# A change to a kernel

A Trainium2 kernel in raw Bass. Each change is traced through the code before it is run; then its result is given, and at the end why.

## The inputs

From the reference program:

~~~python
D_MODEL = 1024
BATCH = 1
SEQ = 512
DEPTH = 2
CTX_LEN = 256
GRID_W = 64
HEAD_DIM = 64
N_HEADS = D_MODEL // HEAD_DIM
CONV_CH = D_MODEL // 2
FOURIER_CH = D_MODEL // 2
FOURIER_GROUP = 64
CONV_WIDTH = 3
WIN_ROWS = 8
WIN_COLS = 16
D_FF = 4 * D_MODEL
N_MOD = 6
EPS = 1e-6
N_META = 16
BLOCK = 128
META_PAD = BLOCK - N_META
ROPE_THETA = 10000.0
NORM_EPS = 1e-6
NEG_INF = -1e30
SWA_HEADS = D_MODEL // (2 * HEAD_DIM)
SWA_KV_HEADS = SWA_HEADS // 4
SWA_GROUP = SWA_HEADS // SWA_KV_HEADS
SWA_WINDOW = 128
SWA_WIDTH = SWA_HEADS * HEAD_DIM
SWA_KV_WIDTH = SWA_KV_HEADS * HEAD_DIM
CONV_CHANNELS = D_MODEL // 2
CONV_WIDTH_2 = 31
CONV_LN_EPS = 1e-5
SB_HEADS = D_MODEL // HEAD_DIM
SB_WIDTH = SB_HEADS * HEAD_DIM
AB_SPLITS = (SWA_WIDTH, SWA_KV_WIDTH, SWA_KV_WIDTH, SWA_WIDTH, 2 * CONV_CHANNELS, CONV_CHANNELS)
AB_IN = sum(AB_SPLITS)
AB_MIX = SWA_WIDTH + CONV_CHANNELS
SB_SPLITS = (SB_WIDTH, SB_WIDTH, SB_WIDTH, SB_WIDTH)
SB_IN = sum(SB_SPLITS)
def setup_inputs(seed=0):
    out = dict(first_inputs(seed))
    for name, value in second_inputs(seed + 1).items():
        if name != "x":
            out[name + "_2"] = value
    return out
def setup_inputs(seed=0):
    import zlib
    import numpy as np
    out = dict(_drawn_inputs(seed))
    spreads = {}
    factors = {'norm_mix_g': 3.977,
     'norm_mlp_g': 17.908,
     'na_q_g': 200.0,
     'na_k_g': 200.0,
     'na_rpb': 200.0,
     'ab_sinks_2': 200.0,
     'ab_conv_ln_b_2': 200.0,
     'meta_tokens_2': 5.068,
     'ab_pre_norm_2': 40.083,
     'ab_conv_b_2': 64.0,
     'ab_conv_ln_g_2': 64.0,
     'ab_post_norm_2': 64.0,
     'sb_pre_norm_2': 56.862,
     'sb_post_norm_2': 64.0,
     'ctx': 6.788,
     'c_ctx': 6.223,
     'na_w_qkv': 5.338,
     'na_w_out': 5.375}
    for name, (base, spread) in spreads.items():
        noise = np.random.default_rng([zlib.crc32(name.encode()), seed]).standard_normal(out[name].shape)
        drawn = base * np.exp(spread * noise) if base else spread * noise
        out[name] = __import__('jax').numpy.asarray(drawn.astype(out[name].dtype))
    for name, factor in factors.items():
        out[name] = (out[name] * factor).astype(out[name].dtype)
    return out
~~~

## The kernel

This version passes the check below. Parts that the changes do not touch are left out, as marked.

~~~python
from contextlib import ExitStack
import numpy as np
import concourse.bass as bass
from concourse import mybir
F32 = mybir.dt.float32
F32R = mybir.dt.float32r
ALU = mybir.AluOpType
ACT = mybir.ActivationFunctionType
AX_X = mybir.AxisListType.X
P = 128
D = 1024
KT_D = D // P
NX = 512
NC = 256
NM = 16
N1 = NX + NC
N2 = NX + NM
HD = 64
HEADS = D // HD
GRID_W, GRID_R = 64, NX // 64
# ... lines 21 to 24 left out
TAPS = 31
# ... lines 26 to 29 left out
TW = 1024
SW = 776
RPB_R, RPB_C = 15, 31
RPB_PAD = 32
# ... lines 34 to 39 stand in the diff
    if layer == 1:
        return []
    tiles = [(q, kk) for q in ada_quads(c) for kk in range(4)]
    first = i if c else i - 1
    return tiles[2 * first:2 * first + 2] if first >= 0 else []
ADA_TURN = 1
def ada_after_in1(i):
    tiles = [(4 + q, kk) for q in range(8) for kk in range(4)]
    if i < 2:
        return tiles[0:4 * i]
# ... lines 50 to 57 stand in the diff
            t(("ada", 0, 4 * q + kk))
    for i in range(6):
        t(("dft", i))
# ... lines 61 to 70 left out
    for layer in range(2):
# ... lines 72 to 101 left out
        t(("out4", m))
# ... lines 103 to 108 stand in the diff
def _groups():
    g = GROUPS.append
# ... lines 111 to 122 stand in the diff
        if i == 8:
            g(("adat", 0, 1))
# ... lines 125 to 192 left out
GROUP = {key: i for i, key in enumerate(GROUPS)}
# ... lines 194 to 197 left out
NH = (NX + NM) // 2
VEC = {}
def _vec():
    at = 0
# ... lines 202 to 204 left out
        VEC[name] = (at, n)
        at += n
    return at
NVEC = _vec()
CON = {}
# ... lines 210 to 216 stand in the diff
NCON = _con()
NA_BASE = [0, 8, 24, 32]
NA_KIND = [0, 1, 1, 2]
NA_WIDE = [16, 8, 0]
NA_VT = [(0, 1), (6, 7), (7, 8), (2, 3)]
def build(nc, stream, xT, ctxT, metaT, vecs, consts, d64, ropes, rpb, out):
    with ExitStack() as ctx:
        def sb(name, shape, dt=F32, scope=ctx):
            return scope.enter_context(nc.sbuf_tensor(name, shape, dt))
        def sem(name):
            return ctx.enter_context(nc.semaphore(name))
        def sems(name, n):
            return [sem(f"{name}{i}") for i in range(n)]
        XT = sb("XT", [P, KT_D, N1])
        raw = sb("raw", [P, 4, TW])
        WH = sb("WH", [P, 4, TW], F32R)
        WL = sb("WL", [P, 4, TW], F32R)
        S = sb("S", [P, 4 * SW])
# ... lines 235 to 245 stand in the diff
        def v(name, j=None, n=1):
            at, width = VEC[name]
            return vec[:, at:at + width] if j is None else vec[:, at + j:at + j + n]
        def c_(name):
            at, width = CON[name]
# ... lines 251 to 264 stand in the diff
            OH2 = sb("OH2", [P, KT_D, NX], F32R, s)
            KT1 = sb("KT1", [P, KT_D, N1], F32, s)
# ... lines 267 to 313 left out
        def pair(g):
            q, kind = g % 4, GROUPS[g][0]
            flat = ps[:, 2 * q:2 * q + 2, :].rearrange("p b n -> p (b n)")
            half2 = kind in ("in3", "rot", "lnsum", "pw", "out3", "k4")
            return flat[:, 512 - N2 // 2:512 + N2 // 2] if half2 else flat
        def ada_rows(layer, s):
            return (ada_rows0[:, s, :], FT[:, s, 0:512])[layer]
# ... lines 321 to 337 left out
        half = TAPS // 2 + 1
# ... lines 339 to 348 left out
        SB_LOWER = range(TILE["q4", 1] + 3, TILE["g4", KT_D - 1] + 4)
# ... lines 350 to 365 left out
        def sem(name):
            return ctx.enter_context(nc.semaphore(name))
        def sems(name, n):
            return [sem(f"{name}{i}") for i in range(n)]
        raw_loaded = sems("raw_loaded", 4)
# ... lines 371 to 386 stand in the diff
        rstd_done = sem("rstd_done")
# ... lines 388 to 451 left out
        ones_set = sem("ones_set")
# ... lines 453 to 458 stand in the diff
        NORM_MOD = [(0, 0), (0, 3), (1, 0), (1, 3), None, None]
        X_GROUP = [None, lambda j: GROUP["out1", j], lambda j: GROUP["down", 0, CHUNKS - 1, j],
                   lambda j: GROUP["out2", j], lambda j: GROUP["down", 1, CHUNKS - 1, j], None]
# ... lines 462 to 465 left out
        ROOT, RSTD = small[:, 16:22], small[:, 24:30]
# ... lines 467 to 475 left out
        def mod_col(layer, sec, j, e):
            at = 2 * (KT_D * sec + j) + e
            return mod[layer][:, at:at + 1]
        MLP_N = [N1, NX]
        MLP_H = [(HH1, HL1), (HH3, HL3)]
        MLP_T = [2 * 14, 2 * 8]
        MLP_G = [2 * 14, 2 * 12]
# ... lines 483 to 497 left out
        def last_group(n):
# ... lines 499 to 501 left out
            if kind == "down":
# ... lines 503 to 510 stand in the diff
                return GROUP["qk1", i + 8 * (kind == "k1")]
            return GROUP[TILES[n]]
        block = ctx.enter_context(nc.Block())
# ... lines 514 to 526 stand in the diff
                    sp.wait_ge(bias_done, 3 * (h - 1))
                for r in range(8):
                    at = RPB_PAD + h * RPB_R * RPB_C + r * RPB_C - 16
# ... lines 530 to 536 stand in the diff
            for w in range(4):
                for t in range(6):
                    g = GROUP["v1", w, t]
                    sp.wait_ge(ps_free[g % 4], turn(g) + 1)
            for t in range(3):
                sp.dma_start(V1s[0:64, t, :], V1[64:128, t, :]).then_inc(v_shift, 16)
                sp.dma_start(V1s[64:128, t, :], V1[0:64, t + 1, :]).then_inc(v_shift, 16)
            for h in range(2, HEADS):
# ... lines 545 to 551 stand in the diff
                    sp.wait_ge(x_done_odd, m // 2 + 1)
                else:
                    sp.wait_ge(x_done, KT_D + m // 2 + 1)
                sp.dma_start(out[m * P:(m + 1) * P, :], XT[:, m, 0:NX]).then_inc(stored, 16)
# ... lines 556 to 566 stand in the diff
                    pool.wait_ge(post_t, KT_D * layer + m + 1)
                    nc.gpsimd.tensor_tensor(XT[:, m, 0:n], XT[:, m, 0:n], y[:, m, 0:n], ALU.add).then_inc(x_done, 1)
            def mask_bias(h, kinds):
# ... lines 570 to 573 left out
                for a in kinds:
                    at = 16 - NA_WIDE[a]
                    nc.gpsimd.tensor_tensor(NA_MASKED[h % 2][:, :, a, :], NA_BIAS[h % 2][:, :, at:at + 32],
                                            mask[:, a:a + 1, :].broadcast_to([P, 8, 32]), ALU.add).then_inc(bias_done, 1)
            def rotate(i):
                g = GROUP["rot", i]
                pool.wait_ge(ps_full[g % 4], turn(g) + 1)
                t, dst = (S0, S1)[i % 2][:, 0:N2], KR[:, 0, :] if i == 0 else QR[:, i - 1, :]
                pool.wait_ge(rope_in, 16)
                nc.gpsimd.tensor_tensor(t, t, rope[:, 0, :], ALU.mult).then_inc(rope_cos, 1)
# ... lines 584 to 595 stand in the diff
                    mask_bias(k // 4 + 1, [k % 4])
                pool.wait_ge(r_done, k + 1)
# ... lines 598 to 616 stand in the diff
                pool.wait_ge(r_done, NS + k + 1)
# ... lines 618 to 650 stand in the diff
                nc.scalar.activation(WH[:, slot, :], raw[:, slot, :], ACT.Copy).then_inc(hi_done[slot], 1)
            def ahead(n, q=None, st=0, sg=0):
                if n + AHEAD < NT:
                    upper(n + AHEAD, q, st, sg)
            def full(g, q=None, sg=0):
                act.wait_ge(ps_full[g % 4], turn(g, q, sg) + 1)
            def free(g, q=None, sg=0):
# ... lines 658 to 670 stand in the diff
                    ins = nc.scalar.activation(ROOT[0:rows, a:b], pair(g)[0:rows, a:b], ACT.Sqrt, bias=c_("eps")[0:rows])
                ins.then_inc(ps_free[g % 4], 1)
            def square(r, j):
                n = NORM_N[r]
                wait_x(act, r, j)
                if j >= 3:
# ... lines 677 to 688 stand in the diff
                    t = (S0, S1)[j % 2]
                    if NORM_MOD[r] is None:
                        nc.scalar.activation(hh[:, j, 0:n], t[:, 0:n], ACT.Copy).then_inc(h_hi, 1)
                        continue
                    layer, sec = NORM_MOD[r]
                    if n > NX:
                        nc.scalar.activation(hh[:, j, NX:n], t[:, NX:n], ACT.Identity, bias=mod_col(layer, sec, j, 1))
                    o, i = hh[:, j, 0:NX], t[:, 0:NX]
# ... lines 697 to 703 stand in the diff
                if i < 4:
                    full(g)
                    nc.scalar.activation(FT[:, i, :], pair(g)[:, 0:N1], ACT.Copy).then_inc(ps_free[g % 4], 1)
                elif i % 3 == 1:
# ... lines 708 to 713 left out
                    nc.scalar.activation(S0[:, 0:N1], pair(g)[:, 0:N1], ACT.Copy).then_inc(ps_free[g % 4], 1)
# ... lines 715 to 989 left out
            def sb_side(j):
# ... lines 991 to 1002 left out
                else:
                    at = NH * (kind == "k1")
# ... lines 1005 to 1027 left out
        def _(dve):
            def full(g, q=None, sg=0):
# ... lines 1030 to 1050 stand in the diff
                full(g, q, MLP_G[0])
# ... lines 1052 to 1068 stand in the diff
                if j >= 2:
                    dve.wait_ge(sq_used, 7 * r + j - 1)
                nc.vector.tensor_tensor(S2[:, 0:n], S2[:, 0:n], (S0, S1)[j % 2][:, 0:n], ALU.add).then_inc(sq_used, 1)
# ... lines 1072 to 1076 left out
            def norm(r):
                n = NORM_N[r]
                hh, hl = NORM_H[r]
                if r:
# ... lines 1081 to 1093 stand in the diff
                    if NORM_MOD[r] is None:
                        nc.vector.tensor_tensor(hl[:, j, 0:n], t[:, 0:n], hh[:, j, 0:n].bitcast(F32), ALU.subtract)\
                          .then_inc(h_ready, 1)
                        return
                    if n > NX:
                        nc.vector.scalar_tensor_tensor(hl[:, j, NX:n], t[:, NX:n], mod_col(layer, sec, j, 1),
                                                       hh[:, j, NX:n].bitcast(F32), ALU.add, ALU.subtract)
                    o, i, h = hl[:, j, 0:NX], t[:, 0:NX], hh[:, j, 0:NX]
                    if r == 2:
                        o, i, h = na_order(o), grid(i), na_order(h)
                    nc.vector.scalar_tensor_tensor(o, i, mod_col(layer, sec, j, 0), h.bitcast(F32), ALU.add,
                                                   ALU.subtract).then_inc(h_ready, 1)
# ... lines 1106 to 1111 stand in the diff
                        nc.vector.scalar_tensor_tensor(t[:, 0:n], XT[:, j, 0:n], v(NORM_G[r], j), pair(g)[:, 0:n],
                                                       ALU.mult, ALU.mult).then_inc(tn_done, 1)
                    else:
                        if n > NX:
                            nc.vector.scalar_tensor_tensor(t[:, NX:n], XT[:, j, NX:n], amul[:, 2 * j + 1:2 * j + 2],
# ... lines 1117 to 1123 stand in the diff
                nc.vector.sem_inc(ps_free[g % 4], 1)
            def x_update(g, m, layer, sec, n, q=None, sg=0, order=False):
                full(g, q, sg)
# ... lines 1127 to 1134 left out
            def mixer_out(kind, layer, r, n, order=False):
                for m in range(KT_D):
                    x_update(GROUP[kind, m], m, layer, 2, n, order=order)
# ... lines 1138 to 1151 stand in the diff
            for i in range(16):
                g = GROUP["in1", i]
                j = (i - 4) // 3
                if i >= 4 and i % 3 == 2:
# ... lines 1156 to 1163 left out
                    nc.vector.sem_inc(ps_free[g % 4], 1)
# ... lines 1165 to 1378 left out
                nc.vector.tensor_tensor(s, s, c_("swamask")[0:q, 0:w], ALU.add).then_inc(s_biased, 1)
# ... lines 1380 to 1459 left out
                nc.vector.tensor_tensor(s, s, c_("sbmask"), ALU.add).then_inc(s_biased, 1)
# ... lines 1461 to 1481 left out
            def sb_side(j):
# ... lines 1483 to 1492 left out
                else:
                    at = NH * (kind == "k1")
# ... lines 1495 to 1498 left out
            def sb_lower(j):
# ... lines 1500 to 1502 left out
                elif kind != "k1" and m + 1 < KT_D:
                    n = TILE["q4" if kind == "q" else "k4", m + 1] + 3
# ... lines 1505 to 1511 stand in the diff
                if j < NB // 2:
# ... lines 1513 to 1525 left out
            post(1)
# ... lines 1527 to 1533 stand in the diff
            def parts(slot, h):
                return ((WH[:, slot, :], h[0]), (WH[:, slot, :], h[1]), (WL[:, slot, :], h[0]))
# ... lines 1536 to 1539 left out
            def project(g, tile, h, n, depth=KT_D, width=P, col=0, ready=None, q=None, st=0, sg=0):
                weights(tile, q, st)
                empty(g, q, sg)
                for k in range(depth):
                    if ready is not None:
                        ready(k)
                    for i, (w, x) in enumerate(parts(tile % 4, h)):
                        lhs = w[:, k * width + col:k * width + col + P]
                        first, last = k == 0 and i == 0, k == depth - 1 and i == 2
# ... lines 1549 to 1559 stand in the diff
                            for w in ws:
                                for cols in column_parts(n):
                                    ins = nc.tensor.matmul(pair(g)[:, cols], w[:, tile % 4, k * P:(k + 1) * P], x[:, k, cols],
                                                           start=(k == 0 and x is h[0] and w is WH),
                                                           stop=(k == KT_D - 1 and x is h[1]))
                            if k == KT_D - 1 and x is h[1]:
                                ins.then_inc(ps_full[g % 4], 1)
            def plain(g, lhs, rhs, n):
                empty(g)
# ... lines 1569 to 1610 stand in the diff
                    empty(g, q, MLP_G[0])
# ... lines 1612 to 1623 stand in the diff
# ... lines 1624 to 1627 left out
                for t in range((n + P - 1) // P):
                    g = GROUP[kind, w, t]
                    at = min(t * P, n - P)
                    empty(g)
                    for k in range(KT_D):
                        for i, (x, rhs) in enumerate(((h[0], WH), (h[0], WL), (h[1], WH))):
                            nc_last = k == KT_D - 1 and i == 2
                            ins = nc.tensor.matmul(pair(g)[:, 0:256], x[:, k, at:at + P],
# ... lines 1636 to 1660 stand in the diff
            for t in range(6):
# ... lines 1662 to 1666 left out
                ins.then_inc(ps_full[g % 4], 1)
# ... lines 1668 to 1677 left out
                tile = TILE["dft", i]
# ... lines 1679 to 1692 left out
            def mixed(k):
                if k < 4:
                    pe.wait_ge(mix_ready, k + 1)
                else:
                    g = GROUP["dft2", k - 4]
                    pe.wait_ge(ps_free[g % 4], turn(g) + 1)
# ... lines 1699 to 1701 left out
            def mlp_up(layer, c, q):
                r = 1 + 2 * layer
                for i in range(4):
                    if c == 0 and i < 2:
                        if i == 0:
                            project_two([(GROUP["up", layer, 0, j], TILE["up", layer, 0, j], MLP_N[layer]) for j in range(2)],
                                        MLP_H[layer], r)
                    else:
# ... lines 1710 to 1716 stand in the diff
                    pe.wait_ge(hid_ready, count if q is None else count + 8 * q)
# ... lines 1718 to 1825 left out
                        ins = nc.tensor.transpose(pair(g)[0:w, t * P:(t + 1) * P], S1[:, t * P:t * P + w], c_("ident"))
# ... lines 1827 to 1861 left out
                    nc.tensor.transpose(bank[:, i * P:(i + 1) * P], p[:, i * P:(i + 1) * P], c_("ident"))
                nc.tensor.transpose(bank[0:NM, w:w + q], p[0:q, w:w + NM], c_("ident")[0:q, 0:q]).then_inc(pt_full, 1)
# ... lines 1864 to 1949 left out
                    nc.tensor.transpose(ps[:, 4 + e, i * P:(i + 1) * P], a[:, i * P:(i + 1) * P], c_("ident"))
                nc.tensor.transpose(sb_meta(k), a[:, w + NM - P:w + NM], c_("ident")).then_inc(pt_full, 1)
# ... lines 1952 to 1979 left out
def shape_constants():
    f = np.float32
# ... lines 1982 to 1988 stand in the diff
# ... lines 1989 to 1993 left out
    for kind, t in ((0, 0), (1, 1), (2, 3)):
# ... lines 1995 to 2004 left out
    d64 = np.concatenate([np.kron(np.eye(2), np.cos(a)), np.kron(np.eye(2), np.sin(a))], 1) * HD ** -0.5
    half = HD // 2
# ... lines 2007 to 2010 left out
    dft = np.zeros((6, P, TW))
    for n, tiles, first in ((NX, 4, 0), (NC, 2, 4)):
        t = n - 1 - np.arange(n)
        a = 2 * np.pi * (np.outer(t, t) % n) / n
        both = np.concatenate([np.cos(a), -np.sin(a)], 1) * n ** -0.5
# ... lines 2016 to 2021 left out
    consts, d64, ropes, dft = shape_constants()
# ... lines 2023 to 2027 left out
        kind, i = key[0], key[-1]
# ... lines 2029 to 2039 left out
        if kind in ("q1", "k1", "v1"):
# ... lines 2041 to 2045 left out
        if kind in ("q4", "k4", "v4", "g4"):
# ... lines 2047 to 2051 left out
        return np.repeat(col(x), 2, axis=1)
# ... lines 2053 to 2063 left out
        "sinks": np.tile(a["ab_sinks_2"][0][None, :], (P, 1)),
    }
    arrays = {
        "stream": np.stack([tile(key) for key in TILES]),
# ... lines 2068 to 2080 left out
~~~

## The check

Each version is built for the chip and then run in the instruction-level simulator with its race detector on. The run must end, and the outputs must be finite and agree with the reference within bounds. A version can fail by a data race, a semaphore race, a deadlock, NaN or inf, wrong values, a read of memory that it has not written, or a refusal by the build. The simulator fills memory that was never written with NaN and refuses most reads of bytes that still belong to an earlier tile. The race detector takes semaphore waits and drains, with what follows from them, as order. Queue order serves between TensorE's matmuls and transposes, except in the row-tile case below; on another engine it does not order a compute instruction's write after an earlier compute instruction's read, whatever the distance. It also counts as data races, when nothing orders them, two engines on one PSUM bank and 32-partition quadrant, reads included; two matmuls from different row tiles of one tiling mode into one bank and quadrant; and two Pool instructions in which different Q7 cores both read or both write the same 16 partitions, the cores being counted from each operand's start partition. A wait on an engine's compute instruction covers its earlier compute instructions. Most reads of SBUF or PSUM bytes last written under another tensor's name are refused, padding included.

## Change 1, to the kernel above

~~~diff
--- before.py
+++ after.py
@@ -34,6 +34,7 @@
 WIDE = 48
 TILES = []
 ADA_FIRST = 16
+FIRST_QUADS = (0, 2, 1, 3)
 def ada_quads(c):
     return [3 * (c // 2)] if c % 2 == 0 else [3 * (c // 2) + 1, 3 * (c // 2) + 2]
 def ada_after_up(layer, c, i):
@@ -50,8 +51,9 @@
     return tiles[2 * i:2 * i + 2]
 def _order():
     t = TILES.append
-    for m in range(ADA_FIRST):
-        t(("ada", 0, m))
+    for q in FIRST_QUADS:
+        for kk in range(4):
+            t(("ada", 0, 4 * q + kk))
     for i in range(16):
         t(("in1", i))
         for q, kk in ada_after_in1(i):
@@ -103,6 +105,10 @@
 _order()
 TILE = {key: i for i, key in enumerate(TILES)}
 NT = len(TILES)
+def is_ada(n):
+    return TILES[n][0] == "ada"
+def rounded(n):
+    return sum(m % 4 == n % 4 and not is_ada(m) for m in range(n + 1))
 IN1_COLS = [12, 13, 14, 15] + [x for j in range(4) for x in (j, 4 + j, 8 + j)]
 IN3_COLS = [x for j in range(4) for x in (14 + j, 10 + j)] + [4, 0, 1, 2, 3, 5, 6, 7, 8, 9, 18, 19, 20, 21]
 GROUPS = []
@@ -111,12 +117,12 @@
     def norm(r):
         g(("normc", r))
         g(("norm", r))
-    for q in range(4):
-        g(("adaq", 0, q))
+    g(("adaf", 0))
     norm(0)
-    g(("adat", 0, 0))
     for i in range(16):
         g(("in1", i))
+        if i == 1:
+            g(("adaf", 1))
         for q, kk in ada_after_in1(i):
             if kk == 0:
                 g(("adaq", 0, q))
@@ -210,7 +216,7 @@
 def _con():
     at = 0
     for name, n in (("ident", P), ("mean", P), ("lnmean", P), ("headmean", P), ("rot", P), ("namask", 96),
-                    ("swamask", 2 * P), ("sbmask", P), ("eps", 1), ("lneps", 1), ("meta", 1)):
+                    ("swamask", 2 * P), ("sbmask", P), ("eps", 1), ("lneps", 1), ("meta", 1), ("sel", 2)):
         CON[name] = (at, n)
         at += n
     return at
@@ -235,11 +241,8 @@
         vec = sb("vec", [P, NVEC])
         con = sb("con", [P, NCON])
         mod = [sb(f"mod{i}", [P, 96]) for i in range(2)]
-        ada_sum = sb("ada_sum", [P, 32])
         amul = sb("amul", [P, 16])
         sig_c = sb("sig_c", [P, 16])
-        cond = sb("cond", [P, 16])
-        cond4 = sb("cond4", [P, KT_D, 4], F32R)
         small = sb("small", [P, 32])
         qg8 = sb("qg8", [P, 1])
         S0, S1, S2, S3 = (S[:, i * SW:(i + 1) * SW] for i in range(4))
@@ -251,14 +254,21 @@
             return con[:, at:at + width]
         with ExitStack() as s:
             HH1 = sb("HH1", [P, KT_D, N1], F32R, s)
+            with ExitStack() as s2:
+                sb("below_first_rows", [P, 4, N1], F32, s2)
+                first_rows = sb("first_rows", [P, 4, 512], F32, s2)
             HL1 = sb("HL1", [P, KT_D, N1], F32R, s)
+            with ExitStack() as s2:
+                ADA0 = sb("ADA0", [P, ADA_FIRST, TW], F32, s2)
             GH1 = sb("GH1", [P, KT_D, N1], F32R, s)
             with ExitStack() as s2:
                 sb("below_rows", [P, 4, N1], F32, s2)
                 ada_rows0 = sb("ada_rows0", [P, 4, 512], F32, s2)
             GL1 = sb("GL1", [P, KT_D, N1], F32R, s)
             FT = sb("FT", [P, 4, N1], F32, s)
+            sb("beside_ada", [P, ADA_FIRST * TW - 2 * KT_D * N1 - 4 * N1], F32, s)
             D64 = sb("D64", [P, 2 * P], F32, s)
+            cond = sb("cond", [P, KT_D, 32], F32, s)
         with ExitStack() as s:
             with ExitStack() as s2:
                 QT1 = sb("QT1", [P, KT_D, NX], F32, s2)
@@ -371,16 +381,17 @@
         hi_done = sems("hi_done", 4)
         lo_done = sems("lo_done", 4)
         dft_used = sem("dft_used")
-        ada_added = sem("ada_added")
-        ada_used = sem("ada_used")
+        ada_in = sems("ada_in", 4)
+        ada_rowed = sem("ada_rowed")
+        ada_copied = sem("ada_copied")
         ps_full = sems("ps_full", 4)
         ps_free = sems("ps_free", 4)
         const_in = sem("const_in")
+        d64_in = sem("d64_in")
         x_in = sem("x_in")
         cond_sig = sem("cond_sig")
+        cond_zero = sem("cond_zero")
         cond_mul = sem("cond_mul")
-        cond_hi = sem("cond_hi")
-        cond_lo = sem("cond_lo")
         amul_done = sem("amul_done")
         sq_done = sem("sq_done")
         sq_used = sem("sq_used")
@@ -453,6 +464,8 @@
         stored = sem("stored")
         def turn(index, q=None, step=0):
             return index // 4 if q is None else index // 4 + (step // 4) * q
+        def tile_turn(n, q=None, step=0):
+            return turn(n - ADA_FIRST, q, step)
         NORM_N = [N1, N1, N1, NX, N2, N2]
         NORM_H = [(HH1, HL1), (HH1, HL1), (HH2, HL2), (HH3, HL3), (HH4, HL4), (HH5, HL5)]
         NORM_G = ["gmix0", "gmlp0", "gmix1", "gmlp1", "pre3", "pre4"]
@@ -503,8 +516,6 @@
                 return GROUP[TILES[n][:3] + (2 * i + 1,)]
             if kind == "pw":
                 return GROUP["pw", 2 * i + 1]
-            if kind == "ada":
-                return GROUP["adaq", TILES[n][1], i // 4]
             if kind == "dft":
                 return GROUP["dft2", 3]
             if kind in ("q1", "k1"):
@@ -514,13 +525,22 @@
         @block.sync
         def _(sp):
             rows = stream.rearrange("t p n -> (t p) n")
-            for slot in range(4):
-                sp.dma_start(raw[:, slot, :], stream[slot]).then_inc(raw_loaded[slot], 16)
+            def load_first(slot):
+                sp.dma_start(raw[:, slot, :], stream[ADA_FIRST + slot]).then_inc(raw_loaded[slot], 16)
+            def load_ada(i):
+                sp.dma_start(ADA0[:, 4 * i:4 * i + 4, :], stream[4 * i:4 * i + 4].rearrange("t p n -> p t n"))\
+                  .then_inc(ada_in[i], 16)
+            load_first(0)
+            load_first(1)
+            for i in range(4):
+                load_ada(i)
+            load_first(2)
+            load_first(3)
             def load_tiles(first, last):
-                with sp.Fori(first // 4, last // 4) as i:
+                with sp.Fori((first - ADA_FIRST) // 4, (last - ADA_FIRST) // 4) as i:
                     for slot in range(4):
                         sp.wait_ge(lo_done[slot], i)
-                        sp.dma_start(raw[:, slot, :], rows[bass.ds(4 * P * i + P * slot, P), :])\
+                        sp.dma_start(raw[:, slot, :], rows[bass.ds(4 * P * i + P * (ADA_FIRST + slot), P), :])\
                           .then_inc(raw_loaded[slot], 16)
             def load_bias(h):
                 if h >= 2:
@@ -530,7 +550,7 @@
                     src = bass.AP(rpb.tensor, at, [[1, 16], [RPB_C, 8], [1, WIDE]])
                     sp.dma_start(NA_BIAS[h % 2][r:P:8], src).then_inc(bias_in[h % 2], 16)
             before_bias = (TILE["out2", 0] + 3 + 3) // 4 * 4
-            load_tiles(4, before_bias)
+            load_tiles(ADA_FIRST + 4, before_bias)
             sp.wait_ge(qk_done, 16)
             load_bias(0)
             load_bias(1)
@@ -545,7 +565,7 @@
                 load_bias(h)
             load_tiles(before_bias, NT)
             for n in range(NT // 4 * 4, NT):
-                sp.wait_ge(lo_done[n % 4], n // 4)
+                sp.wait_ge(lo_done[n % 4], tile_turn(n))
                 sp.dma_start(raw[:, n % 4, :], stream[n]).then_inc(raw_loaded[n % 4], 16)
             for m in range(KT_D):
                 if m % 2:
@@ -556,11 +576,13 @@
             sp.wait_ge(stored, 16 * KT_D)
         @block.gpsimd
         def _(pool):
-            def split(slot, count):
-                pool.wait_ge(hi_done[slot], count)
+            def split(n):
+                if is_ada(n):
+                    return
+                slot = n % 4
+                pool.wait_ge(hi_done[slot], rounded(n))
                 nc.gpsimd.tensor_tensor(WL[:, slot, :], raw[:, slot, :], WH[:, slot, :].bitcast(F32),
                                         ALU.subtract).then_inc(lo_done[slot], 1)
-            first = ADA_FIRST // 4
             def post_add(layer):
                 n, y = ((N2, Y3), (NX, Y5))[layer]
                 for m in range(0, KT_D, 1 + layer):
@@ -584,12 +606,11 @@
                 pool.wait_ge(ps_free[g % 4], turn(g) + 1)
                 pool.wait_ge(rope_cos, i + 1)
                 nc.gpsimd.tensor_tensor(dst, dst, t, ALU.add).then_inc(rope_done, 1)
-            def split_tiles(i0, i1):
-                with pool.Fori(i0, i1) as i:
-                    for slot in range(4):
-                        split(slot, i + 1 - first)
-            attention = (TILE["out2", 0] + 3) // 4
-            split_tiles(first, attention)
+            def split_tiles(first, last):
+                for n in range(first, last):
+                    split(n)
+            attention = (TILE["out2", 0] + 3) // 4 * 4
+            split_tiles(ADA_FIRST, attention)
             mask_bias(0, range(3))
             for k in range(NS):
                 if k % 4 < 3 and k // 4 + 1 < HEADS:
@@ -598,19 +619,13 @@
                 p = NA_P[k % 3]
                 r = small[:, 10 + k % 2:11 + k % 2]
                 nc.gpsimd.tensor_tensor(p, p, r.broadcast_to([P, 512]), ALU.mult).then_inc(p_norm, 1)
-            sinks = (TILE["out3", 0] + 3) // 4
-            rotation = TILE["in3", 12] // 4
-            split_tiles(attention, rotation)
-            n = 4 * rotation
+            sinks = (TILE["out3", 0] + 3) // 4 * 4
+            n = attention
             for i in range(5):
-                while n <= TILE["in3", 12 + i]:
-                    split(n % 4, n // 4 + 1 - first)
-                    n += 1
+                split_tiles(n, TILE["in3", 12 + i] + 1)
+                n = TILE["in3", 12 + i] + 1
                 rotate(i)
-            while n % 4:
-                split(n % 4, n // 4 + 1 - first)
-                n += 1
-            split_tiles(n // 4, sinks)
+            split_tiles(n, sinks)
             for k in range(SS):
                 b, h = SWA_STEPS[k]
                 q, n = P if b < 4 else NM, SWA_FULL[b] * P + NM
@@ -618,33 +633,27 @@
                 p = SWA_P[k % 3][0:q, 0:n]
                 r = small[0:q, 10 + k % 2:11 + k % 2]
                 nc.gpsimd.tensor_tensor(p, p, r.broadcast_to([q, n]), ALU.mult).then_inc(p_norm, 1)
-            between = (TILE["out3", KT_D - 1] + 4) // 4
+            between = (TILE["out3", KT_D - 1] + 4) // 4 * 4
             split_tiles(sinks, between)
             post_add(0)
-            split_tiles(between, SB_LOWER[0] // 4)
-            for n in range(SB_LOWER[0] // 4 * 4, SB_LOWER[0]):
-                split(n % 4, n // 4 + 1 - first)
-            for n in range(SB_LOWER[-1] + 1, NT):
-                split(n % 4, n // 4 + 1 - first)
+            split_tiles(between, SB_LOWER[0])
+            split_tiles(SB_LOWER[-1] + 1, NT)
             post_add(1)
         @block.scalar
         def _(act):
             AHEAD = 3
             def upper(n, q=None, st=0, sg=0):
+                if is_ada(n):
+                    return
                 slot = n % 4
-                act.wait_ge(raw_loaded[slot], 16 * turn(n, q, st) + 16)
-                if n >= 4:
-                    kind, layer, i = TILES[n - 4][0], TILES[n - 4][1], TILES[n - 4][-1]
-                    if n - 4 < ADA_FIRST:
-                        pass
-                    elif kind == "dft" and i < 5:
+                act.wait_ge(raw_loaded[slot], 16 * tile_turn(n, q, st) + 16)
+                if not is_ada(n - 4):
+                    kind, i = TILES[n - 4][0], TILES[n - 4][-1]
+                    if kind == "dft" and i < 5:
                         act.wait_ge(dft_used, i + 1)
                     elif kind == "g4" or kind in ("q4", "k4") and i:
                         last = ("g", i) if kind == "g4" else ("q" if kind == "q4" else "k1", i - 1)
                         act.wait_ge(side_full, SIDE_AT[last] + 1)
-                    elif kind == "ada" and i % 4 < 3:
-                        count = 3 * (i // 4 - 4 if layer == 0 else i // 4 + 8) + i % 4 + 1
-                        act.wait_ge(ada_used, count if q is None else count + 9 * q)
                     else:
                         g = last_group(n - 4)
                         act.wait_ge(ps_full[g % 4], turn(g, q, sg) + 1)
@@ -658,13 +667,14 @@
                 act.wait_ge(ps_free[g % 4], turn(g, q, sg) + 1)
             act.dma_start(vec[:], vecs).then_inc(const_in, 16)
             act.dma_start(con[:], consts).then_inc(const_in, 16)
-            act.dma_start(D64[:], d64).then_inc(const_in, 16)
             act.dma_start(XT[:, :, 0:NX], xT.rearrange("(j p) n -> p j n", p=P)).then_inc(x_in, 16)
             act.dma_start(XT[:, :, NX:N1], ctxT.rearrange("(j p) n -> p j n", p=P)).then_inc(x_in, 16)
-            act.wait_ge(const_in, 48)
+            act.dma_start(D64[:], d64).then_inc(d64_in, 16)
+            act.wait_ge(const_in, 32)
             nc.scalar.activation(sig_c[:], v("cond"), ACT.Sigmoid).then_inc(cond_sig, 1)
-            act.wait_ge(cond_mul, 1)
-            nc.scalar.activation(cond4[:, :, 0:2], cond[:].rearrange("p (k c) -> p k c", c=2), ACT.Copy).then_inc(cond_hi, 1)
+            nc.scalar.activation(ROOT[:, 0:1], c_("eps"), ACT.Sqrt)
+            upper(ADA_FIRST)
+            upper(ADA_FIRST + 1)
             def root(g, n):
                 full(g)
                 for rows, a, b in token_parts(n):
@@ -677,12 +687,11 @@
                     act.wait_ge(sq_used, 7 * r + j - 2)
                 dst = (S0, S1)[j % 2] if j else S2
                 nc.scalar.activation(dst[:, 0:n], XT[:, j, 0:n], ACT.Square).then_inc(sq_done, 1)
-            def norm(r, squared=0, after_squares=lambda: None):
+            def norm(r, squared=0):
                 n = NORM_N[r]
                 hh = NORM_H[r][0]
                 for j in range(squared, KT_D):
                     square(r, j)
-                after_squares()
                 root(GROUP["normc", r], n)
                 for j in range(KT_D):
                     act.wait_ge(tn_done, KT_D * r + j + 1)
@@ -697,7 +706,8 @@
                     if r == 2:
                         o, i = na_order(o), grid(i)
                     nc.scalar.activation(o, i, ACT.Identity, bias=mod_col(layer, sec, j, 0)).then_inc(h_hi, 1)
-            norm(0, after_squares=lambda: [upper(n) for n in range(ADA_FIRST, ADA_FIRST + AHEAD)])
+            norm(0)
+            upper(ADA_FIRST + 2)
             for i in range(16):
                 ahead(TILE["in1", i])
                 g = GROUP["in1", i]
@@ -1030,21 +1040,18 @@
                 dve.wait_ge(ps_full[g % 4], turn(g, q, sg) + 1)
             def free(g, q=None, sg=0):
                 dve.wait_ge(ps_free[g % 4], turn(g, q, sg) + 1)
+            nc.vector.memset(cond[:], 0.0).then_inc(cond_zero, 1)
             dve.wait_ge(cond_sig, 1)
-            nc.vector.tensor_tensor(cond[:], sig_c[:], v("cond"), ALU.mult).then_inc(cond_mul, 1)
-            dve.wait_ge(cond_hi, 1)
-            nc.vector.tensor_tensor(cond4[:, :, 2:4], cond[:].rearrange("p (k c) -> p k c", c=2),
-                                    cond4[:, :, 0:2].bitcast(F32), ALU.subtract).then_inc(cond_lo, 1)
+            two = [x.rearrange("p (k c) -> p k c", c=2) for x in (sig_c[:], v("cond"))]
+            dve.wait_ge(cond_zero, 1)
+            nc.vector.tensor_tensor(cond[:, :, 0:2], two[0], two[1], ALU.mult).then_inc(cond_mul, 1)
             nc.vector.tensor_scalar(qg8[:], v("qg"), HD ** -0.5, None, ALU.mult).then_inc(qg_done, 1)
             def ada_quad(layer, quad, q=None):
                 g = GROUP["adaq", layer, quad]
-                first = layer == 0 and quad < 4
-                r = 2 if first else 4
                 full(g, q, MLP_G[0])
-                nc.vector.tensor_scalar(ada_rows(layer, quad % (4 - layer))[0:r], pair(g)[0:r, 0:512], 1.0, None, ALU.mult)\
+                nc.vector.tensor_scalar(ada_rows(layer, quad % (4 - layer)), pair(g)[:, 0:512], 1.0, None, ALU.mult)\
                   .then_inc(ps_free[g % 4], 1)
-                if first:
-                    nc.vector.sem_inc(lo_done[3], 1)
+                nc.vector.sem_inc(lo_done[TILE["ada", layer, 4 * quad + 3] % 4], 1)
             def ada_cols(layer, batch, q=None):
                 g = GROUP["adat", layer, batch]
                 w = 8 * (4 - layer)
@@ -1052,17 +1059,24 @@
                 cols = slice(w * batch, w * batch + w) if q is None else bass.ds(w * batch + w * q, w)
                 at, width = VEC[f"adab{layer}"]
                 bias, to = vec[:, at:at + width][:, cols], mod[layer][:, cols]
-                if layer == 0 and batch == 0:
-                    nc.vector.tensor_tensor(to, pair(g)[:, 0:w], bias, ALU.add).then_inc(ps_free[g % 4], 1)
-                    return
-                both = pair(g)[:, 0:2 * w].rearrange("p (n a e) -> p n a e", a=2, e=2)
-                first = ada_sum[:, 0:w].rearrange("p (n e) -> p n e", e=2)
-                nc.vector.tensor_tensor(first, both[:, :, 0, :], bias.rearrange("p (n e) -> p n e", e=2), ALU.add)\
-                  .then_inc(ada_added, 1)
-                count = batch + 2 * layer + layer
-                dve.wait_ge(ada_added, count if q is None else count + q)
-                nc.vector.tensor_tensor(to.rearrange("p (n e) -> p n e", e=2), first, both[:, :, 1, :], ALU.add)\
+                nc.vector.tensor_tensor(to, pair(g)[:, 0:w], bias, ALU.add).then_inc(ps_free[g % 4], 1)
+            def first_rows_out(i):
+                g = GROUP["adaf", i]
+                dve.wait_ge(ada_rowed, i + 1)
+                nc.vector.tensor_scalar(first_rows[:, 2 * i:2 * i + 2, :].rearrange("p q n -> p (q n)"), pair(g), 1.0, None,
+                                        ALU.mult).then_inc(ada_copied, 1)
+            def first_cols(i):
+                g = GROUP["adaf", i]
+                full(g)
+                at = VEC["adab0"][0]
+                to, bias = (x.rearrange("p (h s c) -> p h s c", h=2, s=2)[:, :, i, :] for x in (mod[0][:, 0:32], vec[:, at:at + 32]))
+                nc.vector.tensor_tensor(to, pair(g)[:, 0:16].rearrange("p (h c) -> p h c", h=2), bias, ALU.add)\
                   .then_inc(ps_free[g % 4], 1)
+                free(g)
+                half = slice(8 * i, 8 * i + 8)
+                nc.vector.scalar_tensor_tensor(amul[:, half], mod[0][:, 16:32][:, half], 1.0, v("gmix0")[:, half],
+                                               ALU.add, ALU.mult).then_inc(amul_done, 1)
+                dve.wait_ge(amul_done, i + 1)
             def norm_sum(r, j):
                 n = NORM_N[r]
                 dve.wait_ge(sq_done, KT_D * r + j + 1)
@@ -1081,13 +1095,16 @@
                     rstd(GROUP["normc", r], n, rstd_done)
                 if NORM_MOD[r] is not None:
                     layer, sec = NORM_MOD[r]
-                    free(GROUP["adat", layer, {0: 0, 1: 2, 2: 3, 3: 3}[r]])
+                if r == 0:
+                    first_cols(0)
+                elif NORM_MOD[r] is not None:
+                    free(GROUP["adat", layer, {1: 2, 2: 3, 3: 3}[r]])
                     nc.vector.scalar_tensor_tensor(amul[:], mod[layer][:, 16 * (sec + 1):16 * (sec + 2)], 1.0,
                                                    v(NORM_G[r]), ALU.add, ALU.mult).then_inc(amul_done, 1)
                 g = GROUP["norm", r]
                 full(g)
-                if NORM_MOD[r] is not None:
-                    dve.wait_ge(amul_done, r + 1)
+                if r and NORM_MOD[r] is not None:
+                    dve.wait_ge(amul_done, r + 2)
                 def lower(j):
                     dve.wait_ge(h_hi, KT_D * r + j + 1)
                     t = (S0, S1)[j % 2]
@@ -1106,6 +1123,10 @@
                 for j in range(KT_D):
                     wait_x(dve, r, j)
                     t = (S0, S1)[j % 2]
+                    if r == 0 and j == 4:
+                        lower(3)
+                        first_rows_out(1)
+                        first_cols(1)
                     if j >= 2:
                         dve.wait_ge(h_ready, KT_D * r + j - 1)
                     if NORM_MOD[r] is None:
@@ -1117,7 +1138,7 @@
                                                            pair(g)[:, NX:n], ALU.mult, ALU.mult)
                         nc.vector.scalar_tensor_tensor(t[:, 0:NX], XT[:, j, 0:NX], amul[:, 2 * j:2 * j + 1],
                                                        pair(g)[:, 0:NX], ALU.mult, ALU.mult).then_inc(tn_done, 1)
-                    if j:
+                    if j and (r, j) != (0, 4):
                         lower(j - 1)
                 lower(KT_D - 1)
                 dve.wait_ge(h_ready, KT_D * r + KT_D)
@@ -1138,14 +1159,10 @@
                     if m >= 2:
                         norm_sum(r, m - 1)
                 norm_sum(r, KT_D - 1)
-            ada_quad(0, 0)
-            ada_quad(0, 1)
             for j in range(1, KT_D):
                 norm_sum(0, j)
-            ada_quad(0, 2)
-            ada_quad(0, 3)
+            first_rows_out(0)
             rstd(GROUP["normc", 0], N1, rstd_done)
-            ada_cols(0, 0)
             norm(0)
             for at in (0, NX + 1, N1 + 2):
                 nc.vector.memset(S1[:, at:at + 1], 0.0).then_inc(zpad_set, 1)
@@ -1505,7 +1522,7 @@
                 else:
                     return
                 slot = n % 4
-                dve.wait_ge(hi_done[slot], n // 4 + 1 - ADA_FIRST // 4)
+                dve.wait_ge(hi_done[slot], rounded(n))
                 nc.vector.tensor_tensor(WL[:, slot, :], raw[:, slot, :], WH[:, slot, :].bitcast(F32), ALU.subtract)\
                   .then_inc(lo_done[slot], 1)
             for j in range(NB // 2 + 3):
@@ -1527,7 +1544,7 @@
         @block.tensor
         def _(pe):
             def weights(n, q=None, st=0):
-                pe.wait_ge(lo_done[n % 4], turn(n, q, st) + 1)
+                pe.wait_ge(lo_done[n % 4], tile_turn(n, q, st) + 1)
             def empty(g, q=None, sg=0):
                 if g >= 4:
                     pe.wait_ge(ps_free[g % 4], turn(g, q, sg))
@@ -1549,11 +1566,13 @@
                         for cols in column_parts(n):
                             ins = nc.tensor.matmul(pair(g)[:, cols], lhs, x[:, k, cols], start=first, stop=last)
                 ins.then_inc(ps_full[g % 4], 1)
-            def project_two(items, h, r):
+            def project_two(items, h, r, halfway=lambda: None):
                 for g, tile, n in items:
                     weights(tile)
                     empty(g)
                 for k in range(KT_D):
+                    if k == KT_D // 2:
+                        halfway()
                     for x, written, ws in ((h[0], h_hi, (WH, WL)), (h[1], h_ready, (WH,))):
                         pe.wait_ge(written, KT_D * r + k + 1)
                         for g, tile, n in items:
@@ -1569,42 +1588,58 @@
                 for cols in column_parts(n):
                     ins = nc.tensor.matmul(pair(g)[:, cols], lhs, rhs[:, cols], start=True, stop=True)
                 ins.then_inc(ps_full[g % 4], 1)
-            def token_rstd(gc, g, n, rstd_ready, count):
+            def token_rstd(gc, g, n, rstd_ready, count, between=lambda: None):
                 empty(gc)
                 for t, w in token_tiles(n):
                     ins = nc.tensor.matmul(pair(gc)[0:w, t:t + 1], S2[:, t * P:t * P + w], c_("mean")[:, 0:1],
                                            start=True, stop=True)
                 ins.then_inc(ps_full[gc % 4], 1)
+                between()
                 empty(g)
                 pe.wait_ge(rstd_ready, count)
                 for t, w in token_tiles(n):
                     ins = nc.tensor.matmul(pair(g)[:, t * P:t * P + w], RSTD[0:w, t:t + 1].broadcast_to([w, P]),
                                            c_("ident")[0:w, 0:w], start=True, stop=True)
                 ins.then_inc(ps_full[g % 4], 1)
-            def norm(r):
+            def norm(r, between=lambda: None):
                 pe.wait_ge(sq_used, 7 * r + 7)
-                token_rstd(GROUP["normc", r], GROUP["norm", r], NORM_N[r], rstd_done, r + 1)
-            def ada_first(quad):
-                g = GROUP["adaq", 0, quad]
+                token_rstd(GROUP["normc", r], GROUP["norm", r], NORM_N[r], rstd_done, r + 1, between)
+            def ada_blocks(o, tiles, half):
+                for k in range(4 * half, 4 * half + 4):
+                    ins = nc.tensor.matmul(o[32 * (k % 4):32 * (k % 4) + 32], cond[:, k, :], tiles[k // 2 - 2 * half][:, 512 * (k % 2):512 * (k % 2) + 512],
+                                           start=(half == 0), stop=(half == 1))
+                    yield k, ins
+            def ada_first(i):
+                g = GROUP["adaf", i]
                 empty(g)
-                for slot in range(4):
-                    pe.wait_ge(raw_loaded[slot], 16 * (quad + 1))
-                    for kb in range(2):
-                        k = 2 * slot + kb
-                        ins = nc.tensor.matmul(pair(g)[0:2, 0:512], cond[:, 2 * k:2 * k + 2],
-                                               raw[:, slot, 512 * kb:512 * kb + 512], start=(k == 0), stop=(k == KT_D - 1))
-                    ins.then_inc(lo_done[slot] if slot < 3 else ps_full[g % 4], 1)
-            def ada_tile(layer, quad, kk, q=None):
-                g, tile = GROUP["adaq", layer, quad], TILE["ada", layer, 4 * quad + kk]
-                if kk == 0:
+                for n in range(2):
+                    pe.wait_ge(ada_in[2 * i + n], 16)
+                    for half in range(2):
+                        at = 4 * (2 * i + n) + 2 * half
+                        for k, ins in ada_blocks(pair(g)[:, 512 * n:512 * n + 512], (ADA0[:, at, :], ADA0[:, at + 1, :]), half):
+                            pass
+                ins.then_inc(ada_rowed, 1)
+            def first_turn(i):
+                g = GROUP["adaf", i]
+                pe.wait_ge(ada_copied, i + 1)
+                for n in range(2):
+                    for x in range(4):
+                        at = 2 * (4 * n + x)
+                        ins = nc.tensor.matmul(pair(g)[:, at:at + 2], first_rows[:, 2 * i + n, x * P:(x + 1) * P], c_("sel"),
+                                               start=True, stop=True)
+                ins.then_inc(ps_full[g % 4], 1)
+            def ada_pair(layer, quad, half, q=None):
+                g, tile = GROUP["adaq", layer, quad], TILE["ada", layer, 4 * quad + 2 * half]
+                if half == 0:
                     empty(g, q, MLP_G[0])
-                weights(tile, q, MLP_T[0])
-                for kb in range(2):
-                    for i, w in enumerate((WH, WL)):
-                        ins = nc.tensor.matmul(pair(g)[0:4, 0:512], cond4[:, 2 * kk + kb, :],
-                                               w[:, tile % 4, 512 * kb:512 * kb + 512],
-                                               start=(kk == 0 and kb == 0 and i == 0), stop=(kk == 3 and kb == 1 and i == 1))
-                ins.then_inc(ada_used if kk < 3 else ps_full[g % 4], 1)
+                for n in (tile, tile + 1):
+                    pe.wait_ge(raw_loaded[n % 4], 16 * tile_turn(n, q, MLP_T[0]) + 16)
+                tiles = [raw[:, n % 4, :] for n in (tile, tile + 1)]
+                for k, ins in ada_blocks(pair(g)[:, 0:512], tiles, half):
+                    if k == KT_D - 1:
+                        ins.then_inc(ps_full[g % 4], 1)
+                    elif k % 2:
+                        ins.then_inc(lo_done[(tile + k // 2 - 2 * half) % 4], 1)
             def ada_rows_in(layer, batch, q=None):
                 g, last = GROUP["adat", layer, batch], GROUP["adaq", layer, (4 - layer) * (batch + 1) - 1]
                 if g - last != 4:
@@ -1612,12 +1647,11 @@
                 pe.wait_ge(ps_free[last % 4], turn(last, q, MLP_G[0]) + 1)
             def ada_turn(layer, batch):
                 g = GROUP["adat", layer, batch]
-                r = 2 if layer == 0 and batch == 0 else 4
                 for n in range(4 - layer):
                     for x in range(4):
-                        at = r * (4 * n + x)
-                        ins = nc.tensor.transpose(pair(g)[:, at:at + r], ada_rows(layer, n)[0:r, x * P:(x + 1) * P],
-                                                  c_("ident")[0:r, 0:r])
+                        at = 2 * (4 * n + x)
+                        ins = nc.tensor.matmul(pair(g)[:, at:at + 2], ada_rows(layer, n)[:, x * P:(x + 1) * P], c_("sel"),
+                                               start=True, stop=True)
                 ins.then_inc(ps_full[g % 4], 1)
             def values(kind, h, w, n):
                 t0 = TILE[kind, 2 * w]
@@ -1636,25 +1670,26 @@
                                                    rhs[:, s0:s0 + 2, k * P:(k + 1) * P],
                                                    start=(k == 0 and i == 0), stop=nc_last)
                     ins.then_inc(ps_full[g % 4], 1)
-            pe.wait_ge(const_in, 48)
+            pe.wait_ge(const_in, 32)
             pe.wait_ge(cond_mul, 1)
-            for quad in range(4):
-                ada_first(quad)
-            norm(0)
-            ada_rows_in(0, 0)
-            ada_turn(0, 0)
-            pe.wait_ge(cond_lo, 1)
+            ada_first(0)
+            norm(0, between=lambda: first_turn(0))
             H1 = (HH1, HL1)
+            def second_half():
+                ada_first(1)
+                first_turn(1)
             for i in range(16):
                 if i == 0:
-                    project_two([(GROUP["in1", j], TILE["in1", j], N1) for j in range(2)], H1, 0)
+                    project_two([(GROUP["in1", j], TILE["in1", j], N1) for j in range(2)], H1, 0, second_half)
                 elif i > 1:
                     project(GROUP["in1", i], TILE["in1", i], H1, N1)
                 for quad, kk in ada_after_in1(i):
-                    ada_tile(0, quad, kk)
+                    if kk % 2:
+                        ada_pair(0, quad, kk // 2)
                 if i == 8:
                     ada_rows_in(0, 1)
                     ada_turn(0, 1)
+            pe.wait_ge(d64_in, 16)
             for i in range(4):
                 g = GROUP["in1", i]
                 pe.wait_ge(ps_free[g % 4], turn(g) + 1)
@@ -1710,7 +1745,8 @@
                         project(GROUP["up", layer, c, i], TILE["up", layer, c, i], MLP_H[layer], MLP_N[layer],
                                 q=q, st=MLP_T[layer], sg=MLP_G[layer])
                     for quad, kk in ada_after_up(layer, c, i):
-                        ada_tile(1, quad, kk, q)
+                        if kk % 2:
+                            ada_pair(1, quad, kk // 2, q)
             def mlp_down(layer, c, q):
                 def hidden(k):
                     count = 4 * (CHUNKS * layer + c) + k + 1
@@ -1982,7 +2018,8 @@
     con = {"ident": np.eye(P), "mean": np.full((P, P), 1.0 / D), "lnmean": np.full((P, P), 1.0 / HALF),
            "headmean": np.kron(np.eye(2), np.full((HD, HD), 1.0 / HD)),
            "eps": np.full((P, 1), EPS), "lneps": np.full((P, 1), LN_EPS),
-           "meta": (np.arange(P)[:, None] >= P - NM).astype(float)}
+           "meta": (np.arange(P)[:, None] >= P - NM).astype(float),
+           "sel": (np.arange(P)[:, None] % 32 == np.arange(2)[None, :]).astype(float)}
     rot = np.zeros((P, P))
     for d in range(P):
         if d % HD < HD // 2:
~~~

### Trace

1. The diff in order, without judgement.
- FIRST_QUADS and `_order`: the first 16 tiles become quads 0, 2, 1, 3.
- `is_ada` and `rounded` are new. `_groups` drops adaq 0..3 and adat(0,0), and adds adaf 0 first and adaf 1 after in1 1.
- "sel" adds 2 columns to `con`.
- ada_sum and cond4 go. `cond` moves to scope s as [P,8,32]. first_rows, ADA0 and beside_ada are new.
- Semaphores ada_in, ada_rowed, ada_copied, d64_in and cond_zero are new. `tile_turn` subtracts 16.
- SP loads tiles 16..19 into `raw` and tiles 0..15 into ADA0.
- Pool splits only tiles that are not ada, unrolled.
- ACT's `upper` skips ada tiles, and drops the wait when n-4 is ada.
- DVE gets first_rows_out and first_cols, and norm(0) is split at j = 4.
- PE gets ada_blocks in four column quadrants, ada_first, first_turn, ada_pair, and `sel` matmuls instead of transposes.

2. Space. Base bytes: XT 24576, raw+WH+WL 49152, S 12416, con 1125*4 = 4500, mod 768, amul 64, sig_c 64, small 128, qg8 4, which sum to 91672. Scope s: four of 24576 = 98304, FT 12288, beside_ada 16384-12288-3072 = 1024 elements = 4096, D64 1024, cond 1024, which sum to 116736. Together that is 208408 of about 212,800, which in this scope leaves about 4,400 bytes for `vec`, or about 1,100 columns. The lines that size NVEC are left out. The names seen (adab 2*96, cond 16, gains of 16 each, 4*31 taps) suggest about 500 columns, so it probably fits. This cannot be closed to the byte.

3. Overlays. ADA0 is 16*4096 = 65536 bytes from the end of HL1. GH1+GL1+FT+beside_ada = 24576+24576+12288+4096 = 65536, so D64 and cond lie just past it. first_rows begins 12288 bytes into HL1, which is row j = 4 (3072 bytes each), and ends within j = 6. Can `lower` overwrite first_rows before PE reads it? lower(0..3) write bytes below 12288. lower(4) comes after first_cols(1), whose `full(g)` waits for first_turn(1). Closed on both halves, and the tensor names never cross.

4. Writers over ADA0. FT is written by ACT after `full(g)` of in1 0, whose ps_full comes at k = 7, after `halfway`. ada_rows0 covers bytes 36864..45056 of ADA0 (tiles 9 to 10). It is written after ps_full of adaq 4, later on PE than ada_first(1). Both are ordered by a PE completion that covers the earlier matmuls.

5. Groups by number: adaf0 = 0, normc = 1, norm = 2, in1_0 = 3, in1_1 = 4, adaf1 = 5, adaq4 = 6, in1_2 = 7. Bank pairs are 0, 1, 2, 3, 0, 1, 2, 3. in1_1 waits ps_free[0] >= 1, given by first_cols(0). adaf1 waits ps_free[1] >= 1, given by `root`. first_cols(1) frees to 2, and `free(g)` asks turn(5)+1 = 2. The halfway work touches pair 1 only, while pairs 3 and 0 keep their open sums.

6. Is there a cycle at the middle? PE at k = 4 has consumed h_ready >= 4. DVE at j = 4 runs `lower(3)` first, then waits ada_rowed >= 2. PE does ada_first(1), then waits ada_copied >= 2, which DVE gives; first_turn(1) fills, and DVE proceeds. ACT has tn_done 4 for j = 3. `(r, j) != (0, 4)` prevents a second lower(3). At the start, PE issues ada_first(0) and normc before first_turn(0), while DVE copies the rows after norm_sum(7) and before rstd. There is no cycle.

7. Values of the matmuls. `start=(half == 0)` falls once per quadrant 32*(k%4). The Trainium skill's PSUM page clears written bits per bank and written quadrant, so the four starts do not disturb one another, and k = 4..7 accumulate. cond[:, k, :] has 32 columns, zeroed by the memset behind cond_zero, so all 128 output rows are defined. `sel` adds rows 32a+c into column c. Tile choice k//2 - 2*half gives 0,0,1,1 in each half. All four blocks use the full row range, so there is no row-tile conflict.

8. Columns. adaf0 holds quads 0 and 2. `(h s c)` with s = 0 picks columns 0..7 and 16..23: shift and scale for j 0..3. adaf1 gives 8..15 and 24..31. The amul halves match j < 4 and j >= 4. amul_done reaches 2 in norm 0, then r+2 = 3, 4, 5. ACT's bias reads follow tn_done, which is later on DVE than the mod write.

9. Tile counters. Loads: tiles 16..19 give raw_loaded 16; Fori i = 1 loads row block 4i+16+slot = 20+slot after lo_done >= 1. ada_pair signals at k = 1, 3, 5 for kk 0, 1, 2; kk 3 comes through DVE's sem_inc after ps_full. Order of tiles: 16, 17 in1; 18..21 ada; 22 in1; 23, 24 ada. Pairs are adjacent and begin at even kk. Every tile gives exactly one lo_done. Each next increment of a slot needs a reload that followed SP's wait, so increments from Pool, PE and DVE cannot stand in for each other.

10. Does dropping `upper`'s wait when n-4 is ada expose WH? Tile 22: raw_loaded needs lo_done from tile 18 (ada), given by a PE matmul. The earlier user of the slot comes before it in PE order. In general the last WH/WL reader precedes the ada tile on PE, and PE completion covers it. For kk 3 the path runs through ps_full. Pool's WL write follows hi_done. This holds.

11. `upper(n+AHEAD, q)` in the MLP loop decides `is_ada` from the template. A loop that ended at chunk 7 would skip a real q1 tile. The loop bounds are left out. Chunk 0 is special, since `project_two` takes no q there, and X_GROUP ties the next norm to the down of chunk CHUNKS-1, so chunks 1..6 in pairs are likely. From c = 1 on each chunk starts up, ada, ada, so the crossing from 6 to 7 would agree with the template. Probably sound, not proven.

12. cond lives in scope s and is read by ada_pair(1) only during the layer-0 MLP. Visible second-scope loads such as those into `V1s` follow qk_done. An early memset of a later tensor there cannot be seen. D64 has d64_in before its PE use. const_in falls to 32 with two DMAs. The extra Sqrt writes ROOT[:, 0:1]; the later `root` waits on normc, which follows ACT squares issued after it, so the writes are ordered.

13. ada_quad now copies 128 rows. ada_rows0 and FT[:, s, 0:512] already reserved those bytes on all partitions, and PE reads them after ps_free of the last quad.

14. Weighing: no fault found. The riskiest new access is first_rows inside HL1, closed by `full(g)` in first_cols(1) before lower(4). What remains is the unseen loop peeling (a deadlock if wrong), the size of vec, and early writers over cond. The forecast is that the version passes.

Verdict before the run: it passes the check (chance of passing: 82 in 100).

### Result

The version passed the check. It also gave the right result on a Trainium2 chip.

## Why change 1 passed

A near version deadlocked:

~~~text
DeadlockException: Deadlock detected!
simulate(): machine quiescent with 61 timeline(s) still parked — deadlock:
  core 0 I-1199: parked on SemWait { wait: SyncWait { sync_type: semaphore, id: 105, ant_name: Some("hi_done1"), wait_mode: sem_ge_imm, wait_value: Some(69), wait_reg: None }, receive_overhead_ns: 35 }
  core 0 I-17394: parked on SemWait { wait: SyncWait { sync_type: semaphore, id: 158, ant_name: Some("side_free"), wait_mode: sem_ge_imm, wait_value: Some(1), wait_reg: None }, receive_overhead_ns: 29 }
[cut]
~~~

From that version to this one:

~~~diff
--- before.py
+++ after.py
@@ -1523,5 +1523,5 @@
                     return
                 slot = n % 4
-                dve.wait_ge(hi_done[slot], n // 4 + 1 - ADA_FIRST // 4)
+                dve.wait_ge(hi_done[slot], rounded(n))
                 nc.vector.tensor_tensor(WL[:, slot, :], raw[:, slot, :], WH[:, slot, :].bitcast(F32), ALU.subtract)\
                   .then_inc(lo_done[slot], 1)
~~~

The most fragile place, as the near version's run shows, is the count on `hi_done`. Before the change ACT's `upper` rounded every streamed tile after the first 16, ada tiles included, so `n // 4 + 1 - ADA_FIRST // 4` was the right count. Now `upper` returns at `if is_ada(n)`, so an ada tile raises `lo_done` but not `hi_done`. DVE's lower-half wait must therefore count only the rounded tiles of the slot, and `rounded(n)` does.

The near version kept the old formula. Its message parks I-1199 on `hi_done1` at 69. That is Pool's wait for tile 353, whose `rounded` is 69; the formula stands in DVE's `sb_lower`, where it gives 79 in slot 3 for n = 331: 82 + 1 - 4. Tiles 19, 23, ..., 331 are 79 tiles, but tile 23 at least is ada, so ACT has given at most 78 increments by then. A later increment of `hi_done3` needs a reload of slot 3, which waits for `lo_done[3]`, and that comes from the DVE `sb_lower` instruction behind this wait. The `side_free` wait is likely downstream; the message does not name the pair.

The rule, a wait must not exceed the increments that can arrive before it, follows from the code. `tile_turn` stays right for `lo_done` because every tile from 16 on raises it once. The passing version was also right on a Trainium2 chip.

The trace in hindsight. No step decided it: step 9 counts `lo_done` well, but `hi_done` was never counted against `rounded`. Step 10 only says "Pool's WL write follows hi_done", and DVE's `sb_lower` wait, the one that broke nearby, is not examined.

Step 10's "The earlier user of the slot comes before it in PE order" is empty for its own example: for tile 22, tile 18 is slot 2's first stream tile, since tile 14 goes to ADA0, so `WH` slot 2 has no earlier user. Its conclusion that dropping the wait is safe still holds.

Steps 2, 11 and 12 rest on left-out lines or a guess (size of `vec`, loop bounds, early writers over `cond`). The pass settles that the build fits, that nothing hangs, and that no such writer spoils `cond`.

To carry over. When a change lets some tiles skip a stage, recount every wait on that stage's semaphore in each engine separately from the semaphores that those tiles still raise.
